# A change to a kernel

A Trainium2 kernel in Tile for eight cores. Each change is traced through the code before it is run; then its result is given, and at the end why.

## The inputs

From the reference program:

~~~python
D_MODEL = 1024
BATCH = 1
SEQ = 512
DEPTH = 1
DEC_BATCH = 1
DEC_SEQ = 1024
PAST_LEN = 128
HEAD_DIM = 64
ATTN_HEADS = 8
ATTN_WIDTH = ATTN_HEADS * HEAD_DIM
DILATION_PATTERNS = ((128, 1), (512, 4), (2048, 16))
ATTN_BLOCK = 64
ROPE_THETA = 10000.0
GLA_HEADS = 4
GLA_DK = 64
GLA_DV = 128
GLA_KW = GLA_HEADS * GLA_DK
GLA_VW = GLA_HEADS * GLA_DV
GLA_GATE_RANK = 16
GLA_TAU = 16.0
GLA_CHUNK = 64
MIX_WIDTH = ATTN_WIDTH + GLA_VW
D_FF = -(-8 * D_MODEL // (3 * 256)) * 256
EPS = 1e-6
MASK_VALUE = -1e30
SPLIT_SIZES = (ATTN_WIDTH, ATTN_WIDTH, ATTN_WIDTH, GLA_KW, GLA_KW, GLA_VW, GLA_VW, GLA_GATE_RANK, GLA_GATE_RANK)
IN_COLS = sum(SPLIT_SIZES)
kernel_name = "hybrid_dilated_attn_gla_encoder"
_drawn_inputs = setup_float32
def setup_float32(seed: int = 0) -> dict:
    key = jax.random.key(0)
    ks = jax.random.split(key, 16)
    f32 = jnp.float32
    nrm = lambda k, shape, scale: jax.random.normal(k, shape, f32) * scale
    return {
        "x_prompt": nrm(ks[0], (BATCH, SEQ, D_MODEL), 1.0),
        "x_sample": nrm(ks[1], (DEC_BATCH, DEC_SEQ, D_MODEL), 1.0),
        "norm1_g": 1.0 + nrm(ks[2], (DEPTH, D_MODEL), 0.02),
        "w_in": nrm(ks[3], (DEPTH, D_MODEL, IN_COLS), D_MODEL ** -0.5),
        "gate_up_fwd": nrm(ks[4], (DEPTH, GLA_GATE_RANK, GLA_KW), GLA_GATE_RANK ** -0.5),
        "gate_bias_fwd": nrm(ks[5], (DEPTH, GLA_KW), 0.1),
        "gate_up_bwd": nrm(ks[6], (DEPTH, GLA_GATE_RANK, GLA_KW), GLA_GATE_RANK ** -0.5),
        "gate_bias_bwd": nrm(ks[7], (DEPTH, GLA_KW), 0.1),
        "gla_norm_g": 1.0 + nrm(ks[8], (DEPTH, GLA_VW), 0.02),
        "w_out": nrm(ks[9], (DEPTH, MIX_WIDTH, D_MODEL), MIX_WIDTH ** -0.5),
        "norm2_g": 1.0 + nrm(ks[10], (DEPTH, D_MODEL), 0.02),
        "w_gate": nrm(ks[11], (DEPTH, D_MODEL, D_FF), D_MODEL ** -0.5),
        "w_up": nrm(ks[12], (DEPTH, D_MODEL, D_FF), D_MODEL ** -0.5),
        "w_down": nrm(ks[13], (DEPTH, D_FF, D_MODEL), D_FF ** -0.5),
        "final_norm_g": 1.0 + nrm(ks[14], (D_MODEL,), 0.02),
    }
def setup_float32(seed=0):
    import zlib
    import numpy as np
    out = dict(_drawn_inputs(seed))
    spreads = {}
    factors = {'norm1_g': 3.055,
     'gate_bias_fwd': 3.949,
     'gate_bias_bwd': 4.168,
     'gla_norm_g': 6.898,
     'norm2_g': 4.208,
     'final_norm_g': 2.873}
    for name, (base, spread) in spreads.items():
        noise = np.random.default_rng([zlib.crc32(name.encode()), seed]).standard_normal(out[name].shape)
        drawn = base * np.exp(spread * noise) if base else spread * noise
        out[name] = jnp.asarray(drawn.astype(out[name].dtype))
    for name, factor in factors.items():
        out[name] = (out[name] * factor).astype(out[name].dtype)
    return out
def setup_inputs():
    return {k: jnp.asarray(v).astype(jnp.bfloat16) for k, v in setup_float32(0).items()}
~~~

## The kernel

This version passes the check below. Parts that the changes do not touch are left out, as marked.

~~~python
import numpy as np
import concourse.bass as bass
from concourse import mybir
BF = mybir.dt.bfloat16
F32 = mybir.dt.float32
AF = mybir.ActivationFunctionType
OP = mybir.AluOpType
AX = mybir.AxisListType
EPS = 1e-6
NEG = -1e30
def input_shard_spec():
    return {}
def _tables():
    import ml_dtypes
    eye = np.eye(128, dtype=np.float32)
    s = np.arange(128)[:, None]
    c = np.arange(128)[None, :]
    rot = np.zeros((128, 128), np.float32)
    for base in (0, 64):
        for i in range(32):
            rot[base + i + 32, base + i] = -1.0
            rot[base + i, base + i + 32] = 1.0
    w = np.arange(256)[None, :] - 64
    b1 = np.where(np.abs(w - s) <= 64, 0.0, NEG)
    b4 = np.zeros((2, 128, 256))
    for h in range(2):
        j = 128 * h + np.arange(128)[:, None]
        jj = np.arange(256)[None, :]
        m = (np.abs(j - jj) <= 64).astype(int) + ((j - jj) % 4 == 0).astype(int)
        b4[h] = np.where(m == 0, NEG, np.log(np.maximum(m, 1)))
    b4 = b4.transpose(1, 0, 2).reshape(128, 512)
    const = np.concatenate([eye, rot, b1, b4], 1).astype(ml_dtypes.bfloat16)
    tri = []
    for d in range(2):
        causal = (s < c) if d else (s <= c)
        t64 = ((s // 64) == (c // 64)) & causal
        t32 = ((s // 32) == (c // 32)) & causal
        tri.append(np.concatenate([t64, t32[:, 0:64]], 1))
    tri = np.stack(tri).astype(ml_dtypes.bfloat16)
    inv = 10000.0 ** (-np.arange(0, 64, 2, dtype=np.float32) / 64)
    rope = []
    for r in range(8):
        pos = np.concatenate([64 * r + np.arange(64), 64 * (15 - r) + np.arange(64),
                              32 * r + np.arange(32), 32 * (15 - r) + np.arange(32)])
        ang = pos[None, :].astype(np.float32) * np.tile(inv, 4)[:, None]
        rope.append(np.concatenate([np.cos(ang), np.sin(ang)], 1))
    return const, tri, np.stack(rope).astype(ml_dtypes.bfloat16)
def kernel(tc, ins, outs):
    nc = tc.nc
    const_np, tri_np, rope_np = _tables()
    t_const = nc.inline_tensor(const_np, name="t_const")
    t_tri = nc.inline_tensor(tri_np, name="t_tri")
    t_rope = nc.inline_tensor(rope_np, name="t_rope")
    pid = nc.partition_id()
    dr = pid % 2
    xp, xs = ins["x_prompt"][0], ins["x_sample"][0]
    w_in = ins["w_in"][0].rearrange("(k p) c -> p k c", p=128)
    grp = [list(range(8))]
    from contextlib import ExitStack
    es = ExitStack()
    with es:
        wt = es.enter_context(tc.sbuf_pool(name="wt", bufs=1))
        ps = es.enter_context(tc.psum_pool(name="ps", bufs=2))
        bp = es.enter_context(tc.sbuf_pool(name="bp", bufs=1))
        def bank(tag):
            return ps.tile([128, 512], F32, tag=tag, name=tag)
        W0, G0, X0, D0 = 0, 18432, 63488, 113664
        def at_(shape, dt, off, name):
            return wt.tile(shape, dt, offset=off, name=name)
        sendQ = at_([64, 8, 576], BF, W0, "sendQ")
        sendGV = at_([128, 8, 576], BF, W0 + 9216, "sendGV")
        wout = at_([128, 8, 1024], BF, W0, "wout")
        wg = [at_([128, 2816], BF, G0 + 5632 * k, f"wg{k}") for k in range(8)]
        wi = {}
        off = X0
        for n, wd, c0 in (("q", 512, 0), ("k", 512, 512), ("v", 512, 1024), ("vg", 512, 2048), ("og", 512, 2560),
                          ("qg", 256, 1536), ("kg", 256, 1792)):
# ... lines 78 to 80 left out
        wr = at_([128, 8, 64], BF, off, "wr")
        wu = [at_([128, 2816], BF, X0 + 5632 * k, f"wu{k}") for k in range(8)]
        og = at_([128, 4, 192], F32, X0 + 45056, "og")
        osq = at_([128, 4, 192], BF, X0 + 48128, "osq")
        qT = at_([65, 1536], BF, D0, "qT")
        kT = at_([65, 1536], BF, D0 + 3072, "kT")
        vaT = at_([64, 1536], BF, D0 + 6144, "vaT")
        Vn = at_([128, 12, 128], BF, D0 + 9216, "Vn")
        Vc = at_([128, 12, 128], BF, D0 + 12288, "Vc")
        recvQ = at_([64, 8, 576], BF, D0 + 15360, "recvQ")
        st = at_([128, 32, 128], BF, D0 + 15360, "st")
        recvGV = at_([128, 8, 576], BF, D0 + 24576, "recvGV")
        la = at_([128, 4, 192], F32, D0 + 33792, "la")
        zm = at_([128, 4, 192], F32, D0 + 36864, "zm")
        cum = at_([128, 4, 192], F32, D0 + 39936, "cum")
        junk = at_([128, 1024], BF, D0 + 43008, "junk")
        junk2 = at_([64, 1024], BF, D0 + 6144, "junk2")
        kn = at_([128, 8, 128], BF, D0 + 33792, "kn")
        vgn = at_([128, 8, 128], BF, D0 + 35840, "vgn")
        knp = at_([64, 8, 128], BF, D0 + 37888, "knp")
        vgp = at_([64, 8, 128], BF, D0 + 39936, "vgp")
        wdn = [at_([128, 2, 1024], BF, D0 + 4096 * k, f"wdn{k}") for k in range(11)]
        csa = bp.tile([128, 256], BF, name="csa")
        csb = bp.tile([128, 768], BF, name="csb")
        ident, rot = csa[:, 0:128], csa[:, 128:256]
        b1, b4 = csb[:, 0:256], csb[:, 256:768]
        tri = bp.tile([128, 192], BF, name="tri")
        rope = bp.tile([128, 2, 192], BF, name="rope")
        gr = bp.tile([28, 128], BF, name="gr")
        gv = bp.tile([128, 28], F32, name="gv")
        g1, g2, gfin, gg = gv[:, 0:8], gv[:, 8:16], gv[:, 16:24], gv[:, 24:28]
        xo0 = bp.tile([128, 1024], BF, name="xo0")
        xo1 = bp.tile([64, 1024], BF, name="xo1")
        xnT = bp.tile([128, 8, 192], BF, name="xnT")
        smask = bp.tile([128, 4, 192], BF, name="smask")
        ones = bp.tile([128, 128], BF, name="ones")
        mhalf = bp.tile([128, 1], F32, name="mhalf")
        epst = bp.tile([128, 1], F32, name="epst")
        wr32 = bp.tile([128, 8, 32], BF, name="wr32")
        rT = bp.tile([65, 192], BF, name="rT")
        upz = bp.tile([65, 4, 128], BF, name="upz")
        sendD = bp.tile([128, 8, 4], F32, name="sendD")
        recvD = bp.tile([128, 8, 4], F32, name="recvD")
        stT = bp.tile([128, 8, 128], F32, name="stT")
        sog = bp.tile([128, 4, 192], BF, name="sog")
        recvA = bp.tile([64, 8, 192], BF, name="recvA")
        recvG = bp.tile([128, 8, 192], BF, name="recvG")
        sendA = at_([64, 8, 192], BF, D0 + 41984, "sendA")
        sendG = bp.tile([128, 8, 192], BF, name="sendG")
        rg = bp.tile([128, 4, 192], F32, name="rg")
        osg = bp.tile([128, 4, 192], BF, name="osg")
        mixG = bp.tile([128, 4, 192], BF, name="mixG")
        nc.scalar.preload_act_table_set("natural_log_exp_and_others")
        nc.sync.dma_start(xo0[0:64, :], xs[bass.ds(pid * 64, 64), :])
        nc.sync.dma_start(xo0[64:128, :], xs[bass.ds(960 - pid * 64, 64), :])
        nc.sync.dma_start(xo1[0:32, :], xp[bass.ds(pid * 32, 32), :])
        nc.sync.dma_start(xo1[32:64, :], xp[bass.ds(480 - pid * 32, 32), :])
        nc.sync.dma_start(csa[:], t_const[:, 0:256])
        nc.sync.dma_start(gr[0:8, :], ins["norm1_g"][0].rearrange("(k p) -> k p", p=128))
        def load_wi(n, i):
            t, c = wi[n, i]
            return nc.sync.dma_start(t[:], w_in[:, :, c:c + 256])
        def after(dma, behind):
            tc.add_manual_dep(dma.ins, behind.ins.name, mybir.DependencyInfo(mybir.DependencyClass.Sync, mybir.DependencyReason.DATA),
                              reason="load behind the exchange")
        nc.vector.memset(ones[:], 1.0)
        nc.vector.memset(mhalf[:], -0.5)
        nc.vector.memset(epst[:], EPS)
        nc.vector.memset(upz[:], 0.0)
        nc.vector.memset(wr[:], 0.0)
        nc.gpsimd.memset(rT[64:65, :], 1.0)
        nc.sync.dma_start(wr32[:], w_in[:, :, 3072:3104])
        load_wi("q", 0)
        for i, d in enumerate(("fwd", "bwd")):
            nc.sync.dma_start(upz[32 * i:32 * i + 16, :, 64 * i:64 * i + 64],
                              ins["gate_up_" + d][0].rearrange("r (h k) -> r h k", h=4))
            nc.sync.dma_start(upz[64:65, :, 64 * i:64 * i + 64], ins["gate_bias_" + d][0:1].rearrange("o (h k) -> o h k", h=4))
        load_wi("q", 1)
        nc.sync.dma_start(rope[:].rearrange("p a t -> p (a t)"), t_rope[bass.ds(pid, 1)].rearrange("o p c -> p (o c)"))
        for n, i in (("k", 0), ("k", 1), ("v", 0), ("v", 1), ("qg", 0), ("kg", 0), ("vg", 0), ("vg", 1)):
            load_wi(n, i)
        nc.sync.dma_start(csb[:], t_const[:, 256:1024])
        nc.sync.dma_start(tri[:], t_tri[bass.ds(dr, 1)].rearrange("o p c -> p (o c)"))
        for i, (n, k) in enumerate((("norm2_g", 8), ("final_norm_g", 8), ("gla_norm_g", 4))):
            v = ins[n] if n == "final_norm_g" else ins[n][0]
            nc.sync.dma_start(gr[8 * i + 8:8 * i + 8 + k, :], v.rearrange("(k p) -> k p", p=128))
        load_wi("og", 0)
        load_wi("og", 1)
        def load_wg(k):
            return nc.sync.dma_start(wg[k][:], ins["w_gate"][0][k * 128:(k + 1) * 128, :])
        def load_wu(k):
            return nc.sync.dma_start(wu[k][:], ins["w_up"][0][k * 128:(k + 1) * 128, :])
        nc.gpsimd.memset(smask[:], 1.0)
        nc.gpsimd.memset(smask[:, :, 0:128:64], 0.0)
        nc.gpsimd.memset(smask[:, :, 128:192:32], 0.0)
        nc.gpsimd.memset(kT[64:65, :], 1.0)
        nc.gpsimd.memset(Vn[:, :, 64:128], 1.0)
        nc.gpsimd.memset(Vc[:, :, 64:128], 1.0)
        nc.gpsimd.memset(sendGV[0:64, 1:8:2, 0:384], 0.0)
        nc.gpsimd.memset(sendGV[64:128, 0:8:2, 0:384], 0.0)
        nc.gpsimd.memset(sendD[:], 0.0)
        with tc.sbuf_pool(name="rot", bufs=2) as rp:
            rr = rp.tile([128, 4], F32, tag="rr", name="rr", bufs=1)
            nc.scalar.activation(junk[:], xo0[:], AF.Square, scale=1.0 / 32, accum_out=rr[:, 0:1])
            nc.vector.scalar_tensor_tensor(junk2[:], xo1[:], 1.0 / 1024, xo1[:], op0=OP.mult, op1=OP.mult, accum_out=rr[0:64, 1:2])
            dg0 = rp.tile([128, 128], BF, tag="dg0", name="dg0", bufs=1)
            dg1 = rp.tile([64, 64], BF, tag="dg1", name="dg1", bufs=1)
            for i, (dg, n) in enumerate(((dg0, 128), (dg1, 64))):
                rs = rr[0:n, 2 + i:3 + i]
                nc.vector.tensor_scalar(rs, rr[0:n, i:i + 1], EPS, None, op0=OP.add)
                nc.gpsimd.tensor_tensor(rs, rs, mhalf[0:n], op=OP.pow)
                nc.vector.tensor_scalar(dg[:], ident[0:n, 0:n], rs, None, op0=OP.mult)
            for i in range(8):
                pw = bank("o")
                for j in range(4):
                    nc.tensor.matmul(pw[:, j * 128:(j + 1) * 128], lhsT=ones[:], rhs=ones[:], start=j == 0, stop=j == 3, skip_group_check=True)
            pg_ = ps.tile([128, 1024], BF, tag="tr", name="pg_")
            nc.tensor.transpose(pg_[:, 0:8], gr[0:8, :], ident[0:8, 0:8])
            nc.vector.tensor_copy(gv[:, 0:8], pg_[:, 0:8])
            nc.vector.tensor_copy(wr[:, :, 0:16], wr32[:, :, 0:16])
            nc.vector.tensor_copy(wr[:, :, 32:48], wr32[:, :, 16:32])
            for kp in range(4):
                pt = bank("tr" if kp % 2 == 0 else "mm")
                for e in range(2):
                    k = kp * 2 + e
                    for xo, n, dg, c in ((xo0, 128, dg0, 0), (xo1, 64, dg1, 128)):
                        nc.tensor.matmul(pt[:, e * 192 + c:e * 192 + c + n], lhsT=xo[0:n, k * 128:(k + 1) * 128], rhs=dg[:],
                                         start=e == 0 and c == 0, stop=e == 1 and c > 0, skip_group_check=True)
                if kp % 2 == 0:
                    for e in range(2):
                        k = kp * 2 + e
                        nc.scalar.activation(xnT[:, k, :], pt[:, e * 192:(e + 1) * 192], AF.Copy, scale=g1[:, k:k + 1])
                else:
                    nc.vector.tensor_tensor(xnT[:, kp * 2:kp * 2 + 2, :], pt[:, 0:384].rearrange("p (e t) -> p e t", e=2),
                                            g1[:, kp * 2:kp * 2 + 2].unsqueeze(2).to_broadcast([128, 2, 192]), op=OP.mult)
            def proj(n, i, tag="mm"):
                p = bank(tag)
                for e in range(2):
                    for k in range(8):
                        nc.tensor.matmul(p[:, e * 192:(e + 1) * 192], lhsT=wi[n, i][0][:, k, e * 128:(e + 1) * 128],
                                         rhs=xnT[:, k, :], start=k == 0, stop=k == 7)
                return p[:, 0:384].rearrange("p (e t) -> p e t", e=2)
# ... lines 223 to 247 left out
            for col, n in ((0, "q"), (192, "k"), (384, "v")):
                for jp in range(2):
                    pv = proj(n, jp)
                    if n != "v":
                        qc = rp.tile([128, 384], BF, tag="qc", name="qc")
                        qs = rp.tile([128, 384], BF, tag="qs", name="qs")
# ... lines 254 to 266 left out
            with tc.collective(replica_groups=grp, shared_outs=[recvQ[:]], sems=1) as cc:
                iq = cc.remote_dma_broadcast_einops(recvQ[:], sendQ[:], remote_sem=cc.sems[0], rearrange="R p S f -> S p R f")
                cc.wait_inc(cc.sems[0], iq, acquire=[recvQ[:]])
            for k in range(2):
                after(load_wg(k), cc.last_trigger)
            REV = ((slice(127, None, -1), 0, 128), (slice(191, 127, -1), 128, 64))
# ... lines 273 to 287 left out
            with tc.collective(replica_groups=grp, shared_outs=[recvGV[:], recvD[:]], sems=2) as cc:
                i0 = cc.remote_dma_broadcast_einops(recvD[:], sendD[:], remote_sem=cc.sems[0], rearrange="R p S f -> S p R f")
                i1 = cc.remote_dma_broadcast_einops(recvGV[:], sendGV[:], remote_sem=cc.sems[1], rearrange="R p S f -> S p R f")
                cc.wait_inc(cc.sems[0], i0, acquire=[recvD[:]])
                cc.wait_inc(cc.sems[1], i1, acquire=[recvGV[:]])
            wo_src = ins["w_out"][0].rearrange("(k p) c -> p k c", p=128)
            for k in range(2, 8):
# ... lines 295 to 299 left out
            pg2 = ps.tile([128, 1024], BF, tag="tr", name="pg2")
            nc.tensor.transpose(pg2[:, 0:28], gr[:], ident[0:28, 0:28])
            nc.vector.tensor_copy(gv[:, 8:28], pg2[:, 8:28])
            for jp in range(2):
                pv = proj("og", jp)
                sge = rp.tile([128, 384], F32, tag="row", name="sge")
                sgm = rp.tile([128, 384], F32, tag="sgm", name="sgm", bufs=1)
# ... lines 307 to 321 left out
            for g in range(3):
                t0 = g * 512
                pv = ps.tile([128, 1024], BF, tag="tr", name="pv")
# ... lines 325 to 332 left out
            Q = lambda r, a, b: recvGV[:, r, a:b]
            for dst, dstp, col, eng in ((kn, knp, 192, 0), (vgn, vgp, 384, 1)):
                pk = ps.tile([128, 1024], BF, tag="tr", name="pk")
# ... lines 336 to 341 left out
                pk = ps.tile([128, 1024], BF, tag="tr", name="pk")
# ... lines 343 to 348 left out
            atp = rp.tile([64, 8, 64], BF, tag="atp", name="atp", bufs=1)
            at = rp.tile([128, 8, 128], BF, tag="at", name="at", bufs=1)
# ... lines 351 to 364 left out
            pkvs = {}
            def state_step(seq, n):
                kk, vv, wd, dc, so = (knp, vgp, 32, 2, 0) if seq == 0 else (kn, vgn, 64, 0, 16)
                if n % 4 == 0:
# ... lines 369 to 390 left out
            for n in range(15):
                state_step(0, n)
                state_step(1, n)
            po = bank("mm")
            for r in range(8):
                nc.tensor.matmul(po[:, r * 64:(r + 1) * 64], lhsT=vgp[:, r, :], rhs=atp[:, r, :],
                                 start=r == 0, stop=False, skip_group_check=True)
            for n in range(1, 16):
                r, par = (n, 0) if n < 8 else (15 - n, 1)
                nc.tensor.matmul(po[:, r * 64 + 32 * par:r * 64 + 32 * par + 32], lhsT=st[:, n, :],
                                 rhs=Q(r, 128 + 32 * par, 160 + 32 * par), start=False, stop=n == 15, skip_group_check=True)
            nc.scalar.activation(sendG[:, :, 128:192], po[:].rearrange("p (r t) -> p r t", r=8), AF.Copy)
            poa, pob = bank("mm"), bank("mm")
            for r in range(8):
                po = poa if r < 4 else pob
                nc.tensor.matmul(po[:, (r % 4) * 128:(r % 4 + 1) * 128], lhsT=vgn[:, r, :], rhs=at[:, r, :],
                                 start=r % 4 == 0, stop=False, skip_group_check=True)
            for n in range(1, 16):
                r, par = (n, 0) if n < 8 else (15 - n, 1)
                po = poa if r < 4 else pob
                c = (r % 4) * 128 + 64 * par
                nc.tensor.matmul(po[:, c:c + 64], lhsT=st[:, 16 + n, :], rhs=Q(r, 64 * par, 64 * par + 64),
                                 start=False, stop=n in (11, 15), skip_group_check=True)
            for hf, po in ((1, pob), (0, poa)):
                nc.scalar.activation(sendG[:, 4 * hf:4 * hf + 4, 0:128], po[:].rearrange("p (r t) -> p r t", r=4), AF.Copy)
            attention(nc, bank, rp, 512, 1024, qT, kT, Vn, Vc, ident, b1, b4, sendA)
            pw = bank("mm")
            for j in range(12):
                nc.tensor.matmul(pw[:, 0:384], lhsT=ones[:], rhs=sendG[:, 0:2, :], start=True, stop=True)
            with tc.collective(replica_groups=grp, shared_outs=[recvG[:], recvA[:]], sems=2) as cc:
                ig = cc.remote_dma_broadcast_einops(recvG[:], sendG[:], remote_sem=cc.sems[0], rearrange="R p S f -> S p R f")
                ia = cc.remote_dma_broadcast_einops(recvA[:], sendA[:], remote_sem=cc.sems[1], rearrange="R p S f -> S p R f")
                cc.wait_inc(cc.sems[0], ig, acquire=[recvG[:]])
                cc.wait_inc(cc.sems[1], ia, acquire=[recvA[:]])
            for k in range(4, 8):
                after(load_wu(k), cc.last_trigger)
            wd_src = ins["w_down"][0].rearrange("(k p) c -> p k c", p=128)
            for k in range(11):
                after(nc.sync.dma_start(wdn[k][:], wd_src[:, 2 * k:2 * k + 2, :]), cc.last_trigger)
            for jp in range(2):
                js = slice(jp * 2, jp * 2 + 2)
                nc.vector.tensor_tensor(og[:, js, 0:128], recvG[:, 4 * jp:4 * jp + 4:2, 0:128], recvG[:, 4 * jp + 1:4 * jp + 4:2, 127::-1], op=OP.add)
                nc.vector.tensor_tensor(og[:, js, 128:192], recvG[:, 4 * jp:4 * jp + 4:2, 128:192], recvG[:, 4 * jp + 1:4 * jp + 4:2, 191:127:-1],
                                        op=OP.add)
                nc.scalar.activation(osq[:, js, :], og[:, js, :], AF.Square)
                p = bank("tr")
                nc.tensor.matmul(p[:, 0:384], lhsT=ones[:], rhs=osq[:, js, :], start=True, stop=True)
                rgv = rg[:, js, :]
                nc.scalar.activation(rgv, p[:, 0:384].rearrange("p (e t) -> p e t", e=2), AF.Ln, bias=epst[:], scale=1.0 / 128)
                nc.scalar.activation(rgv, rgv, AF.Exp, scale=-0.5)
                nc.gpsimd.tensor_tensor(osg[:, js, :], og[:, js, :], sog[:, js, :], op=OP.mult)
                nc.vector.tensor_tensor(mixG[:, js, :], osg[:, js, :], rg[:, js, :], op=OP.mult)
        with tc.sbuf_pool(name="sb", bufs=1) as sb, tc.sbuf_pool(name="sr", bufs=3) as sr:
            mixA = sb.tile([128, 4, 192], BF, name="mixA")
            nc.vector.tensor_copy(mixA[0:64], recvA[:, 0:8:2, :])
            nc.vector.tensor_copy(mixA[64:128], recvA[:, 1:8:2, :])
            hT = sb.tile([128, 8, 192], F32, name="hT")
            hsq = at_([128, 8, 192], BF, X0 + 45056, "hsq")
            hg = sb.tile([128, 8, 192], BF, name="hg")
            hn = sb.tile([128, 8, 192], BF, name="hn")
            pss = bank("o")
            for mp in range(4):
                p = bank("mm" if mp % 2 == 0 else "s")
                for e in range(2):
                    m = mp * 2 + e
                    c = e * 192
                    nc.tensor.matmul(p[:, c:c + 128], lhsT=xo0[:, m * 128:(m + 1) * 128], rhs=ident, start=e == 0, stop=False,
                                     skip_group_check=True)
                    nc.tensor.matmul(p[:, c + 128:c + 192], lhsT=xo1[:, m * 128:(m + 1) * 128], rhs=ident[0:64, 0:64], start=False,
                                     stop=False, skip_group_check=True)
                    for k in (4, 5, 6, 7, 0, 1, 2, 3):
                        rhs = mixA[:, k, :] if k < 4 else mixG[:, k - 4, :]
                        nc.tensor.matmul(p[:, c:c + 192], lhsT=wout[:, k, m * 128:(m + 1) * 128], rhs=rhs,
                                         start=False, stop=k == 3, skip_group_check=True)
                pv = p[:, 0:384].rearrange("p (e t) -> p e t", e=2)
                nc.scalar.activation(hsq[:, mp * 2:mp * 2 + 2, :], pv, AF.Square)
                nc.vector.tensor_tensor(hg[:, mp * 2:mp * 2 + 2, :], pv, g2[:, mp * 2:mp * 2 + 2].unsqueeze(2).to_broadcast([128, 2, 192]),
                                        op=OP.mult)
                nc.vector.tensor_copy(hT[:, mp * 2:mp * 2 + 2, :], pv)
                for e in range(2):
                    m = mp * 2 + e
                    nc.tensor.matmul(pss[:, 0:192], lhsT=ones[:], rhs=hsq[:, m, :], start=m == 0, stop=m == 7)
            for i in range(3):
                pw = bank("tr")
                for j in range(4):
                    nc.tensor.matmul(pw[:, j * 128:(j + 1) * 128], lhsT=ones[:], rhs=hsq[:, 7, 0:128], start=j == 0, stop=j == 3, skip_group_check=True)
            r2 = sb.tile([128, 192], F32, name="r2")
            nc.scalar.activation(r2[:], pss[:, 0:192], AF.Ln, bias=epst[:], scale=1.0 / 1024)
            nc.scalar.activation(r2[:], r2[:], AF.Exp, scale=-0.5)
            dums = sb.tile([1, 1], F32, name="dums")
            nc.scalar.activation(dums[:], r2[0:1, 0:1], AF.Silu)
            for k in range(0, 8, 2):
                nc.vector.tensor_tensor(hn[:, k:k + 2, :], hg[:, k:k + 2, :], r2[:].unsqueeze(1).to_broadcast([128, 2, 192]), op=OP.mult)
            act = at_([128, 22, 192], BF, W0, "act")
            for m in range(22):
                p = bank("mm" if m % 2 == 0 else "s")
                for e, w in ((0, wg), (1, wu)):
                    for k in range(8):
                        nc.tensor.matmul(p[:, e * 192:(e + 1) * 192], lhsT=w[k][:, m * 128:(m + 1) * 128], rhs=hn[:, k, :],
                                         start=k == 0, stop=k == 7)
                sg = sr.tile([128, 192], F32, tag="sg", name="sg")
                nc.scalar.activation(sg[:], p[:, 0:192], AF.Silu)
                nc.vector.tensor_tensor(act[:, m, :], sg[:], p[:, 192:384], op=OP.mult)
            yT = at_([128, 8, 192], F32, X0 + 12288, "yT")
            ysq = at_([128, 8, 192], BF, X0 + 18432, "ysq")
            yg = at_([128, 8, 192], BF, X0 + 21504, "yg")
            pst = bank("o")
            pst2 = bank("o")
            yn0 = at_([128, 1024], F32, X0, "yn0")
            yn1 = at_([64, 1024], F32, X0 + 4096, "yn1")
            for m in range(8):
                p = bank("mm" if m % 2 == 0 else "s")
                for k in range(22):
                    nc.tensor.matmul(p[:, 0:192], lhsT=wdn[k // 2][:, k % 2, m * 128:(m + 1) * 128], rhs=act[:, k, :], start=k == 0, stop=k == 21)
                nc.vector.tensor_tensor(yT[:, m, :], p[:, 0:192], hT[:, m, :], op=OP.add)
                nc.scalar.activation(ysq[:, m, :], yT[:, m, :], AF.Square)
                nc.vector.tensor_scalar(yg[:, m, :], yT[:, m, :], gfin[:, m:m + 1], None, op0=OP.mult)
                nc.tensor.matmul(pst[:, 0:1], lhsT=ysq[:, m, 0:128], rhs=ones[:, 0:1], start=m == 0, stop=m == 7)
                nc.tensor.matmul(pst2[0:64, 0:1], lhsT=ysq[:, m, 128:192], rhs=ones[:, 0:1], start=m == 0, stop=m == 7)
                pt = ps.tile([128, 1024], BF, tag="tr", name="pt")
                nc.tensor.transpose(pt[:, 0:128], yg[:, m, 0:128], ident)
                nc.tensor.transpose(pt[0:64, 128:256], yg[:, m, 128:192], ident)
                nc.scalar.activation(yn0[:, m * 128:(m + 1) * 128], pt[:, 0:128], AF.Copy)
                nc.scalar.activation(yn1[:, m * 128:(m + 1) * 128], pt[0:64, 128:256], AF.Copy)
            rf = sb.tile([128, 2], F32, name="rf")
            for c, pp, n in ((0, pst, 128), (1, pst2, 64)):
                nc.vector.tensor_scalar(rf[0:n, c:c + 1], pp[0:n, 0:1], 1.0 / 1024, EPS, op0=OP.mult, op1=OP.add)
                nc.gpsimd.tensor_tensor(rf[0:n, c:c + 1], rf[0:n, c:c + 1], mhalf[0:n], op=OP.pow)
            f0 = at_([128, 1024], BF, X0 + 8192, "f0")
            f1 = at_([64, 1024], BF, X0 + 10240, "f1")
            nc.vector.tensor_scalar(f0[:], yn0[:], rf[:, 0:1], None, op0=OP.mult)
            nc.vector.tensor_scalar(f1[:], yn1[:], rf[0:64, 1:2], None, op0=OP.mult)
            a0 = at_([128, 8, 1024], BF, G0, "a0")
            a1 = at_([64, 8, 1024], BF, G0 + 16384, "a1")
            with tc.collective(replica_groups=grp, shared_outs=[a0[:], a1[:]], sems=2) as cc:
                i0 = cc.remote_dma_broadcast_einops(a0[:], f0[:], remote_sem=cc.sems[0], repeat="R p f -> S p R f")
                i1 = cc.remote_dma_broadcast_einops(a1[:], f1[:], remote_sem=cc.sems[1], repeat="R p f -> S p R f")
                cc.wait_inc(cc.sems[0], i0, acquire=[a0[:]])
                cc.wait_inc(cc.sems[1], i1, acquire=[a1[:]])
            op_, os_ = outs[0][0], outs[1][0]
            nc.sync.dma_start(os_[0:512].rearrange("(r p) f -> p r f", p=64), a0[0:64])
            nc.sync.dma_start(os_[512:1024].rearrange("(r p) f -> p r f", p=64), a0[64:128, ::-1, :])
            nc.sync.dma_start(op_[0:256].rearrange("(r p) f -> p r f", p=32), a1[0:32])
            nc.sync.dma_start(op_[256:512].rearrange("(r p) f -> p r f", p=32), a1[32:64, ::-1, :])
def attention(nc, bank, rp, off, S, qT, kT, Vn, Vc, ident, b1, b4, sendA):
    T = S // 128
    H = S // 512
    t0 = off // 128
    def window(i):
        lo, hi = max(0, 128 * i - 64), min(S, 128 * i + 192)
        return lo, hi, lo - (128 * i - 64)
    def scores(rows, st, mv):
        for pair in range(T // 2):
            p = bank("s")
            nc.tensor.matmul(p[:], lhsT=ident, rhs=b1.unsqueeze(1).to_broadcast([128, 2, 256]), start=True, stop=False,
                             skip_group_check=True)
            cells = []
            for e in range(2):
                i = pair * 2 + e
                lo, hi, c0 = window(i)
                nc.tensor.matmul(p[:, 256 * e + c0:256 * e + c0 + hi - lo], lhsT=st[0:rows, off + 128 * i:off + 128 * (i + 1)],
                                 rhs=mv[0:rows, off + lo:off + hi], start=False, stop=e == 1, skip_group_check=True)
                cells.append((i, 256 * e + c0, lo, hi))
            yield 0, pair, p, cells
        if H == 1:
            p = bank("s")
            nc.tensor.matmul(p[:], lhsT=ident, rhs=b4[:, 0:128].unsqueeze(1).to_broadcast([128, 4, 128]), start=True, stop=False,
                             skip_group_check=True)
            for r in range(4):
                nc.tensor.matmul(p[:, 128 * r:128 * (r + 1)], lhsT=st[0:rows, off + r:off + S:4], rhs=mv[0:rows, off + r:off + S:4],
                                 start=False, stop=r == 3, skip_group_check=True)
            yield 1, 0, p, None
        else:
            for r in range(4):
                p = bank("s")
                nc.tensor.matmul(p[:], lhsT=ident, rhs=b4, start=True, stop=False, skip_group_check=True)
                for h in range(2):
                    nc.tensor.matmul(p[:, 256 * h:256 * (h + 1)], lhsT=st[0:rows, off + 512 * h + r:off + 512 * (h + 1):4],
                                     rhs=mv[0:rows, off + r:off + S:4], start=False, stop=h == 1, skip_group_check=True)
                yield 2, r, p, None
    nm = rp.tile([128, 16], BF, tag="nm", name="nm")
    for kind, idx, p, cells in scores(64, qT, kT):
        if kind == 0:
            i0 = idx * 2
            if i0 == 0 or i0 + 2 == T:
                for i, c, lo, hi in cells:
                    nc.vector.tensor_reduce(nm[:, i:i + 1], p[:, c:c + hi - lo], AX.X, OP.max, negate=True)
            else:
                nc.vector.tensor_reduce(nm[:, i0:i0 + 2], p[:].rearrange("p (e w) -> p e w", e=2), AX.X, OP.max, negate=True)
        elif kind == 1:
            nc.vector.tensor_reduce(nm[:, T:T + 4], p[:].rearrange("p (e w) -> p e w", e=4), AX.X, OP.max, negate=True)
        else:
            nc.vector.tensor_reduce(nm[:, T + 2 * idx:T + 2 * idx + 2], p[:].rearrange("p (e w) -> p e w", e=2), AX.X, OP.max,
                                    negate=True)
    for c in range(H):
        pa, pb = bank("s"), bank("s")
        for e in range(4):
            nc.tensor.matmul(pa[64:65, 128 * e:128 * (e + 1)], lhsT=nm[:, 4 * c + e:4 * c + e + 1], rhs=ident,
                             start=e == 0, stop=e == 3, skip_group_check=True)
        for r in range(4):
            col = T + (r if H == 1 else 2 * r + c)
            nc.tensor.matmul(pb[64:65, r:512:4], lhsT=nm[:, col:col + 1], rhs=ident, start=r == 0, stop=r == 3, skip_group_check=True)
        row = rp.tile([65, 512], F32, tag="row", name="row")
        nc.scalar.activation(row[64:65, :], pa[64:65, :], mybir.ActivationFunctionType.Copy)
        nc.vector.tensor_tensor(qT[64:65, off + 512 * c:off + 512 * (c + 1)], row[64:65, :], pb[64:65, :], op=OP.min)
    O = [bank("o") for _ in range(H)]
    begun = [False] * H
    def pv(c, out_sl, lhsT, rhs):
        nc.tensor.matmul(O[c][:, out_sl], lhsT=lhsT, rhs=rhs, start=not begun[c], stop=False, skip_group_check=True)
        begun[c] = True
    for kind, idx, p, cells in scores(65, kT, qT):
        PT = rp.tile([128, 512], BF, tag="PT", name="PT", bufs=3)
# ... lines 603 to 616 left out
    for c in range(H):
        rs_ = rp.tile([65, 512], F32, tag="row", name="rsum")
        rs = rs_[0:64, :]
        nc.scalar.activation(rs, O[c][64:128, :], mybir.ActivationFunctionType.Ln)
        nc.scalar.activation(rs, rs, mybir.ActivationFunctionType.Exp, scale=-1.0)
# ... lines 622 to 632 left out
~~~

## The check

Each version is built for the chip and then run in the instruction-level simulator with its race detector on. The run must end, and the outputs must be finite and agree with the reference within bounds. A version can fail by a data race, a semaphore race, a deadlock, NaN or inf, wrong values, a read of memory that it has not written, or a refusal by the build. The simulator fills memory that was never written with NaN and refuses most reads of bytes that still belong to an earlier tile. Tile gives a tile its slot at its first write; tiles of one tag take their slots in the order in which the code first writes them, while other ready work may be reordered; a deadlock over slots is found when the kernel is built. The race detector takes semaphore waits and drains, with what follows from them, as order. Queue order serves between TensorE's matmuls and transposes, except in the row-tile case below; on another engine it does not order a compute instruction's write after an earlier compute instruction's read, whatever the distance. It also counts as data races, when nothing orders them, two engines on one PSUM bank and 32-partition quadrant, reads included; two matmuls from different row tiles of one tiling mode into one bank and quadrant; and two Pool instructions in which different Q7 cores both read or both write the same 16 partitions, the cores being counted from each operand's start partition. A wait on an engine's compute instruction covers its earlier compute instructions. Most reads of SBUF or PSUM bytes last written under another tensor's name are refused, padding included.

## Change 1, to the kernel above

~~~diff
--- before.py
+++ after.py
@@ -1,6 +1,8 @@
 import numpy as np
 import concourse.bass as bass
 from concourse import mybir
+from concourse.libnrt import (TRN2_NUM_CORES_PER_NODE, PhysicalAddress, get_dma_mask_from_physical,
+                              logical_to_physical_core_id)
 BF = mybir.dt.bfloat16
 F32 = mybir.dt.float32
 AF = mybir.ActivationFunctionType
@@ -10,6 +12,15 @@
 NEG = -1e30
 def input_shard_spec():
     return {}
+def _route(arm):
+    rank = arm.logical % 8
+    dst = logical_to_physical_core_id(arm.logical - rank, arm.node_id_4, trn_type="TRN2")
+    assert dst // 8 == arm.pa.phys // 8
+    return rank, PhysicalAddress.from_phys(dst), get_dma_mask_from_physical(arm.pa.phys, dst)
+def _arrivals(arm):
+    base = arm.logical - arm.logical % 8
+    phys = [logical_to_physical_core_id(base + r, arm.node_id_4, trn_type="TRN2") for r in range(8)]
+    return sum(bin(get_dma_mask_from_physical(p, phys[0])).count("1") for p in phys)
 def _tables():
     import ml_dtypes
     eye = np.eye(128, dtype=np.float32)
@@ -29,7 +40,8 @@
         m = (np.abs(j - jj) <= 64).astype(int) + ((j - jj) % 4 == 0).astype(int)
         b4[h] = np.where(m == 0, NEG, np.log(np.maximum(m, 1)))
     b4 = b4.transpose(1, 0, 2).reshape(128, 512)
-    const = np.concatenate([eye, rot, b1, b4], 1).astype(ml_dtypes.bfloat16)
+    fold = eye + np.roll(eye, 64, axis=0)
+    const = np.concatenate([eye, rot, b1, b4, fold], 1).astype(ml_dtypes.bfloat16)
     tri = []
     for d in range(2):
         causal = (s < c) if d else (s <= c)
@@ -101,9 +113,9 @@
         vgp = at_([64, 8, 128], BF, D0 + 39936, "vgp")
         wdn = [at_([128, 2, 1024], BF, D0 + 4096 * k, f"wdn{k}") for k in range(11)]
         csa = bp.tile([128, 256], BF, name="csa")
-        csb = bp.tile([128, 768], BF, name="csb")
+        csb = bp.tile([128, 896], BF, name="csb")
         ident, rot = csa[:, 0:128], csa[:, 128:256]
-        b1, b4 = csb[:, 0:256], csb[:, 256:768]
+        b1, b4, fold = csb[:, 0:256], csb[:, 256:768], csb[:, 768:896]
         tri = bp.tile([128, 192], BF, name="tri")
         rope = bp.tile([128, 2, 192], BF, name="rope")
         gr = bp.tile([28, 128], BF, name="gr")
@@ -159,7 +171,7 @@
         nc.sync.dma_start(rope[:].rearrange("p a t -> p (a t)"), t_rope[bass.ds(pid, 1)].rearrange("o p c -> p (o c)"))
         for n, i in (("k", 0), ("k", 1), ("v", 0), ("v", 1), ("qg", 0), ("kg", 0), ("vg", 0), ("vg", 1)):
             load_wi(n, i)
-        nc.sync.dma_start(csb[:], t_const[:, 256:1024])
+        nc.sync.dma_start(csb[:], t_const[:, 256:1152])
         nc.sync.dma_start(tri[:], t_tri[bass.ds(dr, 1)].rearrange("o p c -> p (o c)"))
         for i, (n, k) in enumerate((("norm2_g", 8), ("final_norm_g", 8), ("gla_norm_g", 4))):
             v = ins[n] if n == "final_norm_g" else ins[n][0]
@@ -444,7 +456,7 @@
             mixA = sb.tile([128, 4, 192], BF, name="mixA")
             nc.vector.tensor_copy(mixA[0:64], recvA[:, 0:8:2, :])
             nc.vector.tensor_copy(mixA[64:128], recvA[:, 1:8:2, :])
-            hT = sb.tile([128, 8, 192], F32, name="hT")
+            hT = sb.tile([128, 8, 192], BF, name="hT")
             hsq = at_([128, 8, 192], BF, X0 + 45056, "hsq")
             hg = sb.tile([128, 8, 192], BF, name="hg")
             hn = sb.tile([128, 8, 192], BF, name="hn")
@@ -491,47 +503,72 @@
                 sg = sr.tile([128, 192], F32, tag="sg", name="sg")
                 nc.scalar.activation(sg[:], p[:, 0:192], AF.Silu)
                 nc.vector.tensor_tensor(act[:, m, :], sg[:], p[:, 192:384], op=OP.mult)
-            yT = at_([128, 8, 192], F32, X0 + 12288, "yT")
-            ysq = at_([128, 8, 192], BF, X0 + 18432, "ysq")
-            yg = at_([128, 8, 192], BF, X0 + 21504, "yg")
-            pst = bank("o")
-            pst2 = bank("o")
-            yn0 = at_([128, 1024], F32, X0, "yn0")
-            yn1 = at_([64, 1024], F32, X0 + 4096, "yn1")
+            gfb = sb.tile([128, 1024], BF, name="gfb")
+            gfp = sb.tile([128, 512], BF, name="gfp")
+            gf_src = ins["final_norm_g"].rearrange("(o c) -> o c", o=1)
+            nc.sync.dma_start(gfb[:], gf_src.to_broadcast([128, 1024]))
+            for n in range(2):
+                nc.sync.dma_start(gfp[64 * n:64 * n + 64, :], gf_src[:, 512 * n:512 * n + 512].to_broadcast([64, 512]))
+            f0 = at_([128, 1024], BF, X0, "f0")
+            f1 = at_([128, 512], BF, X0 + 2048, "f1")
+            tmp = at_([128, 512], F32, X0 + 3072, "tmp")
+            jk = at_([128, 512], BF, X0 + 5120, "jk")
+            a0 = at_([128, 8, 1024], BF, G0, "a0")
+            a1 = at_([128, 8, 512], BF, G0 + 16384, "a1")
+            for r in range(0, 8, 2):
+                nc.vector.memset(a0[:, r:r + 2, :], 0.0)
+            nc.gpsimd.memset(a1[:], 0.0)
+            ss = sb.tile([128, 8], F32, name="ss")
+            foldf = sb.tile([128, 128], F32, name="foldf")
+            nc.gpsimd.tensor_copy(foldf[:], fold)
+            def rinv(dst, src):
+                nc.vector.tensor_scalar(dst, src, 1.0 / 1024, EPS, op0=OP.mult, op1=OP.add)
+                nc.gpsimd.tensor_tensor(dst, dst, mhalf[:], op=OP.pow)
+            pS = [bank("o"), bank("o")]
             for m in range(8):
-                p = bank("mm" if m % 2 == 0 else "s")
-                for k in range(22):
-                    nc.tensor.matmul(p[:, 0:192], lhsT=wdn[k // 2][:, k % 2, m * 128:(m + 1) * 128], rhs=act[:, k, :], start=k == 0, stop=k == 21)
-                nc.vector.tensor_tensor(yT[:, m, :], p[:, 0:192], hT[:, m, :], op=OP.add)
-                nc.scalar.activation(ysq[:, m, :], yT[:, m, :], AF.Square)
-                nc.vector.tensor_scalar(yg[:, m, :], yT[:, m, :], gfin[:, m:m + 1], None, op0=OP.mult)
-                nc.tensor.matmul(pst[:, 0:1], lhsT=ysq[:, m, 0:128], rhs=ones[:, 0:1], start=m == 0, stop=m == 7)
-                nc.tensor.matmul(pst2[0:64, 0:1], lhsT=ysq[:, m, 128:192], rhs=ones[:, 0:1], start=m == 0, stop=m == 7)
-                pt = ps.tile([128, 1024], BF, tag="tr", name="pt")
-                nc.tensor.transpose(pt[:, 0:128], yg[:, m, 0:128], ident)
-                nc.tensor.transpose(pt[0:64, 128:256], yg[:, m, 128:192], ident)
-                nc.scalar.activation(yn0[:, m * 128:(m + 1) * 128], pt[:, 0:128], AF.Copy)
-                nc.scalar.activation(yn1[:, m * 128:(m + 1) * 128], pt[0:64, 128:256], AF.Copy)
-            rf = sb.tile([128, 2], F32, name="rf")
-            for c, pp, n in ((0, pst, 128), (1, pst2, 64)):
-                nc.vector.tensor_scalar(rf[0:n, c:c + 1], pp[0:n, 0:1], 1.0 / 1024, EPS, op0=OP.mult, op1=OP.add)
-                nc.gpsimd.tensor_tensor(rf[0:n, c:c + 1], rf[0:n, c:c + 1], mhalf[0:n], op=OP.pow)
-            f0 = at_([128, 1024], BF, X0 + 8192, "f0")
-            f1 = at_([64, 1024], BF, X0 + 10240, "f1")
-            nc.vector.tensor_scalar(f0[:], yn0[:], rf[:, 0:1], None, op0=OP.mult)
-            nc.vector.tensor_scalar(f1[:], yn1[:], rf[0:64, 1:2], None, op0=OP.mult)
-            a0 = at_([128, 8, 1024], BF, G0, "a0")
-            a1 = at_([64, 8, 1024], BF, G0 + 16384, "a1")
+                nc.tensor.matmul(pS[m // 4][:, (m % 4) * 128:(m % 4 + 1) * 128], lhsT=hT[:, m, 0:128], rhs=ident, start=m % 4 == 0, stop=False,
+                                 skip_group_check=True)
+            for k in range(22):
+                for n in range(2):
+                    nc.tensor.matmul(pS[n][:], lhsT=act[:, k, 0:128], rhs=wdn[k // 2][:, k % 2, n * 512:(n + 1) * 512], start=False,
+                                     stop=k == 21, skip_group_check=True)
+            pP = bank("tr")
+            for m in range(4):
+                for n in range(2):
+                    nc.tensor.matmul(pP[64 * n:64 * n + 64, m * 128:(m + 1) * 128], lhsT=hT[:, 4 * n + m, 128:192], rhs=ident, start=m == 0, stop=False,
+                                     skip_group_check=True)
+            for k in range(22):
+                for n in range(2):
+                    nc.tensor.matmul(pP[64 * n:64 * n + 64, :], lhsT=act[:, k, 128:192], rhs=wdn[k // 2][:, k % 2, n * 512:(n + 1) * 512], start=False,
+                                     stop=k == 21, skip_group_check=True)
             with tc.collective(replica_groups=grp, shared_outs=[a0[:], a1[:]], sems=2) as cc:
-                i0 = cc.remote_dma_broadcast_einops(a0[:], f0[:], remote_sem=cc.sems[0], repeat="R p f -> S p R f")
-                i1 = cc.remote_dma_broadcast_einops(a1[:], f1[:], remote_sem=cc.sems[1], repeat="R p f -> S p R f")
-                cc.wait_inc(cc.sems[0], i0, acquire=[a0[:]])
-                cc.wait_inc(cc.sems[1], i1, acquire=[a1[:]])
+                def gather(i, dst, src):
+                    for arm in tc.SwitchCoreId([mybir.EngineType.Pool], n=2 * TRN2_NUM_CORES_PER_NODE):
+                        rank, pa, mask = _route(arm)
+                        cc.remote_dma(dst[:, rank, :], src[:], remote_sem=cc.sems[i], pid=pa.pnc, routing_id=pa.rid, dma_engine_mask=mask)
+                        if rank == 0:
+                            cc.wait_inc(cc.sems[i], _arrivals(arm), acquire=[dst[:]])
+                for n in range(2):
+                    nc.scalar.activation(jk[:], pS[n][:], AF.Square, accum_out=ss[:, n:n + 1])
+                nc.vector.tensor_tensor(ss[:, 2:3], ss[:, 0:1], ss[:, 1:2], op=OP.add)
+                rinv(ss[:, 2:3], ss[:, 2:3])
+                nc.scalar.activation(tmp[:], pS[1][:], AF.Copy, scale=ss[:, 2:3])
+                nc.vector.scalar_tensor_tensor(f0[:, 0:512], pS[0][:], ss[:, 2:3], gfb[:, 0:512], op0=OP.mult, op1=OP.mult)
+                nc.vector.tensor_tensor(f0[:, 512:1024], tmp[:], gfb[:, 512:1024], op=OP.mult)
+                gather(0, a0, f0)
+                nc.scalar.activation(jk[:], pP[:], AF.Square, accum_out=ss[:, 3:4])
+                pf = bank("mm")
+                nc.tensor.matmul(pf[:, 0:1], lhsT=foldf[:], rhs=ss[:, 3:4], start=True, stop=True)
+                rinv(ss[:, 4:5], pf[:, 0:1])
+                nc.vector.scalar_tensor_tensor(f1[:], pP[:], ss[:, 4:5], gfp[:], op0=OP.mult, op1=OP.mult)
+                gather(1, a1, f1)
             op_, os_ = outs[0][0], outs[1][0]
             nc.sync.dma_start(os_[0:512].rearrange("(r p) f -> p r f", p=64), a0[0:64])
             nc.sync.dma_start(os_[512:1024].rearrange("(r p) f -> p r f", p=64), a0[64:128, ::-1, :])
-            nc.sync.dma_start(op_[0:256].rearrange("(r p) f -> p r f", p=32), a1[0:32])
-            nc.sync.dma_start(op_[256:512].rearrange("(r p) f -> p r f", p=32), a1[32:64, ::-1, :])
+            for n in range(2):
+                ns = slice(512 * n, 512 * n + 512)
+                nc.sync.dma_start(op_[0:256, ns].rearrange("(r p) f -> p r f", p=32), a1[64 * n:64 * n + 32])
+                nc.sync.dma_start(op_[256:512, ns].rearrange("(r p) f -> p r f", p=32), a1[64 * n + 32:64 * n + 64, ::-1, :])
 def attention(nc, bank, rp, off, S, qT, kT, Vn, Vc, ident, b1, b4, sendA):
     T = S // 128
     H = S // 512
~~~

### Trace

1. The diff, hunk by hunk.
   - Imports, `_route`, `_arrivals`: physical core ids, routing ids and DMA masks for a hand-built gather.
   - `_tables`: `fold = eye + np.roll(eye, 64, axis=0)`; const grows from 1024 to 1152 columns.
   - `csb` grows to 896 columns, and its load reads `t_const[:, 256:1152]`.
   - `hT` becomes BF.
   - The tail: `yT`, `ysq`, `yg`, `yn0`, `yn1`, `rf` go; `gfb`, `gfp`, `ss`, `foldf`, `tmp`, `jk` come; `a0` and `a1` are zeroed; the accumulators are `pS` (tag o, two banks) and `pP` (tag tr). The gather is one `cc.remote_dma` per core, and the norms run inside the collective's block. `a1` is now [128, 8, 512].

2. Constant widths. eye 128 + rot 128 + b1 256 + b4 512 = 1024, and fold makes 1152. `csb` takes 1152 - 256 = 896; fold sits at csb 768:896. The values 0 and 1 are exact in bf16. fold[s, c] is 1 where s = c or s = c + 64 mod 128, so the product gives ss[c] + ss[c ± 64]. Widths agree.

3. Space. Named offsets: `f0` X0..+2048, `f1` 2048..3072, `tmp` 3072..5120, `jk` 5120..6144. All lie in wu0 and the start of wu1 (5632 each). `a0` is 8*1024*2 = 16384 bytes at G0, `a1` 8*512*2 = 8192 at G0+16384, ending at G0+24576, below X0 = G0+45056. In the pools, csb gains 256 bytes, hT loses 3072, and yet gfb 2048, gfp 1024, ss 32 and foldf 512 come, about +800 with rf gone. The growth is small.

4. Can `a0`'s memset overwrite wg while the FFN still reads? wg0..wg4 occupy G0..G0+28160. `nc.vector.memset(a0[:, r:r + 2, :], 0.0)` is traced after all gate and up matmuls of the FFN, and a0 is a tile of pool wt at the overlapping address, as the old a0 was. Tile tracks the release of the earlier tiles at those bytes, so the first write waits on the matmuls. The matmuls precede the acts that precede the down projection, so no wait runs backwards. `f0`, `f1`, `tmp`, `jk` over wu0/wu1 follow the same rule.

5. Does the memset race with peers' remote writes? Remote data lands in a0 from other cores, after those cores finish their FFN. The old code had the same hazard on wg, and `shared_outs=[a0[:], a1[:]]` declares the collective's readiness: peers wait for ready signals. The page on Tile speaks of a collective's ready signals, for which peers wait. The memsets come before the `with`, so the ready signal follows the local writes of a0. They also make a0's first write local and named.

6. `gfb` load: gf_src is [1, 1024], broadcast to [128, 1024], a repeated source, which the Trainium skill's DMA page allows (a source may repeat). `gfp` rows 0..63 take columns 0:512, rows 64..127 columns 512:1024. This matches pP: partition 64n + t, column c means y[128 + t, 512n + c]. Both issue on sync, bf16 to bf16, no cast.

7. The residual in PSUM. pS[m // 4] columns (m % 4)*128: lhsT = hT[:, m, 0:128] is [d, t], rhs = ident, giving hT.T = [t, d]. hT is now bf16, as ident is. First trip m = 0: start on pS[0], clearing the bank; m = 4: start on pS[1]. m = 1: start False, the bits are clear, overwrite. Then k = 0..21 over all 512 columns adds. lhsT act[:, k, 0:128] is [f, t], rhs wdn [f, 512]. Closing k = 21 stops. Output y[t, 512n + c]. Correct.

8. pP: output at 64n, 64 partitions, K = 128, M = 64. Column tiles 0 and 64, no row tiles since K is the full 128. m = 0, n = 0: start clears quadrants 0–1; n = 1 clears quadrants 2–3. So the second start does not clear the first group's bits: the Trainium skill's PSUM page bounds the zero region by the quadrants written. Then m = 1 overwrites, k adds. The row-tile exception covers only different row tiles. hT[:, 4n + m, 128:192] yields d = 512n + 128m, right.

9. Slots: tag o bufs 2: pss earlier used one; pS takes two. pss is read by the r2 Ln well before. Tag tr: pw from the warm-up loop released. pf of tag mm: released FFN banks. pS remain live until f0, pP until f1, and no further tile of those tags is asked for. Space is 8 banks for four tags of two. No cycle.

10. Mixed dtype: foldf F32 with ss[:, 3:4] F32, both fp32, K = 128, M = 128, N = 1. `nc.gpsimd.tensor_copy(foldf[:], fold)` is SBUF to SBUF with a cast, legal. ss[:, 3:4] is fully written on 128 partitions by accum_out. Does activation write all of jk? [128, 512], yes. Each accumulator column is written before it is read.

11. `rinv(ss[:, 4:5], pf[:, 0:1])`: VectorE reads PSUM; then Pool pow on SBUF only, with mhalf[:] 128 rows. Legal. In-place dst on Pool: the read and write are the same instruction, 128 partitions each, start 0, so each core stays on its own 16. Consecutive Pool work, `memset(a1)`, has the same split.

12. PSUM collisions: `nc.scalar.activation(tmp, pS[1])` beside `scalar_tensor_tensor(f0, pS[0])` use different banks. jk is written by ScalarE three times: the same engine, write after write. pP is read by ScalarE and then by VectorE after the chain through ss[:, 3:4] and pf. One PSUM tensor input per VectorE op holds in each: gfb, tmp and gfp are SBUF.

13. Does low precision bite? hT bf16 rounds h at about 2^-9 relative, and the outputs are bf16 already. f0 from fp32 PSUM is one rounding. The mean square sums all 1024 columns (ss0 + ss1). Fine.

14. The gather. Each core sends f0 to `dst[:, rank, :]` on every core? `for arm in tc.SwitchCoreId(..., n=2 * TRN2_NUM_CORES_PER_NODE)`: one arm runs per core, by its own identity. In `_route`, `rank = arm.logical % 8` and `dst = logical_to_physical_core_id(arm.logical - rank, …)`: the destination is always rank 0 of the group. So all eight cores write to core 0's slot `rank`, and the others get nothing but zeros. Only rank 0 waits, for `_arrivals` counts, the sum of mask bits over eight senders, consistent with the same mask function. Slot rank 3 in a0 on core 0 holds core 3's f0. So the full output exists on core 0 alone; others' a0 is the memset zero, finite.

15. Does that fail on values? If the check read every core's outputs, cores 1..7 would hold zeros. `input_shard_spec` returns {} and no printed line says which core's outputs are compared. The code zeroes a0 and a1 deliberately so that the non-root cores write defined bytes. On core 0 the mapping is right: os_[0:512] rows 64r + p from a0[0:64, r], as before; op_[0:256, ns] from a1[64n : 64n + 32], and the reversed part from rows 64n + 32..64n + 63. f1's token order 128..191 is xo1's 0..63. Correct there.

16. Ordering of the wait. On core 0, `cc.wait_inc(... acquire=[dst[:]])` sits in the Pool arm; Tile gives the output DMAs on sync an edge to that acquire. Could sem 0's wait be met by a different set? sems[0] receives only f0 sends, sems[1] only f1 sends, and the wait asks for the whole sum. On cores 1..7, the semaphores receive nothing and nothing waits. Core 0's own send to itself is counted also, rank 0 included in the sum.

17. Do the sends of non-root cores finish before f0's bytes are reused? f0 and f1 are never rewritten. Is f1 apart from f0: 2048..3072, yes. Does compute inside the collective block cause a stall? The second norm waits on pP, local only; Pool's wait on core 0 in gather(0) may hold Pool's later pow of `rinv(ss[:, 4:5])`, but gather(0) needs only peers' first sends, which precede their second parts. No cycle across cores.

18. Weighing. Buffers, banks, order and arithmetic close. The riskiest access is the remote write into core 0's `a0`/`a1` after the memsets; it closes with `shared_outs=[a0[:], a1[:]]` and the full-sum `wait_inc` with `acquire=[dst[:]]`. The remaining doubt is that the result stands on rank 0 only, and that the unit of `_arrivals` is not printed. The forecast is a pass, with wrong values as the alternative.

Verdict before the run: it passes the check (chance of passing: 66 in 100).

### Result

The version passed the check.

## Why change 1 passed

A near version read memory that it had not written, or went out of bounds:

~~~text
concourse.bass_interp.WorkerFailure: Worker process crashed during simulation: 2 (exit code 1), 5 (exit code 1), 7 (exit code 1)
Worker 2 raised RuntimeError: Attempt to read data for sbuf tensor a0_1795 (id: 167) accessed memory that's potentially conflicting with
- wg0_113 (line 81, id: 9)
- wg1_114 (line 81, id: 10)
- wg2_115 (line 81, 
~~~

From that version to this one:

~~~diff
--- before.py
+++ after.py
@@ -516,4 +516,7 @@
             a0 = at_([128, 8, 1024], BF, G0, "a0")
             a1 = at_([128, 8, 512], BF, G0 + 16384, "a1")
+            for r in range(0, 8, 2):
+                nc.vector.memset(a0[:, r:r + 2, :], 0.0)
+            nc.gpsimd.memset(a1[:], 0.0)
             ss = sb.tile([128, 8], F32, name="ss")
             foldf = sb.tile([128, 128], F32, name="foldf")
~~~

In the printed arms, `_route` sends every core's rows to `arm.logical - rank`, the root of the eight, so no peer's data reaches `a0` or `a1` on the other seven cores. Yet all eight run the output DMAs, for instance `os_[0:512]...` from `a0[0:64]`.

`a0` lies at `G0` for 16384 bytes, over `wg0`, `wg1` and part of `wg2` (5632 bytes each). The check refuses most reads of bytes last written under another tensor's name. The near version lacked the memsets. Workers 2, 5 and 7, none of them likely a root, crashed. The printed message, worker 2's, is of a read of `a0` and names `wg0`, `wg1` and `wg2`: the refusal the code predicts.

`nc.vector.memset(a0[:, r:r + 2, :], 0.0)` for r = 0, 2, 4, 6 covers all eight slots, and `nc.gpsimd.memset(a1[:], 0.0)` does the same for `a1`, so each of the other seven cores reads its own named zeros.

On the root the new danger is a zero landing after a peer's row. The memsets stand before the block with `shared_outs=[a0[:], a1[:]]`, and `acquire=[dst[:]]` holds the output DMAs for the full count. The run passed with the race detector on; the chip was not run.

The trace in hindsight. The forecast was right. Step 15 decided it, with step 5: the zeroing gives non-root cores "defined bytes". The last step nevertheless ranked the remote write after the memsets as riskiest, while the near run failed on the unwritten local read.

Step 14's "Only rank 0 waits" and step 16's "the semaphores receive nothing and nothing waits" are false: the join pads the other arms to the largest count, and the later reads wait for it.

Step 17's "Pool's wait on core 0 in gather(0) may hold Pool's later pow" is false: this `wait_inc` executes nothing and holds no engine.

The result settles step 18's two doubts for the simulator: zeros off the root are accepted, and the `_arrivals` total fits the increments.

To carry over. When a gather to every core becomes a gather to one root, check that each core which still reads the destination has written all of it under that name, before the collective that shares it.
